# A change to a kernel

A Trainium2 kernel in Tile. Each change is traced through the code before it is run; then its result is given, and at the end why.

## The inputs

From the reference program:

~~~python
D_MODEL = 1024
BATCH = 1
SEQ = 128
DEPTH = 1
DEC_BATCH = 1
DEC_SEQ = 1024
PAST_LEN = 128
GRID_W = 64
GLA_HEADS = 4
GLA_DK = D_MODEL // 16
GLA_DV = D_MODEL // 8
GLA_LOWRANK = 16
GLA_GATE_NORM = 16.0
HGRN_HEADS = 4
HGRN_EXPAND = D_MODEL // 8
HGRN_DV = D_MODEL // 8
GLA_KW = GLA_HEADS * GLA_DK
GLA_VW = GLA_HEADS * GLA_DV
HGRN_KW = HGRN_HEADS * HGRN_EXPAND
HGRN_VW = HGRN_HEADS * HGRN_DV
IN_SIZES = (GLA_KW, GLA_KW, GLA_VW, GLA_VW, 2 * GLA_LOWRANK, HGRN_KW, 2 * HGRN_KW, HGRN_VW, HGRN_VW)
IN_WIDTH = GLA_KW * 2 + GLA_VW * 2 + 2 * GLA_LOWRANK + HGRN_KW * 3 + HGRN_VW * 2
FFN_HIDDEN = ((8 * D_MODEL // 3 + 127) // 128) * 128
CONV_W = 3
CHUNK = 16
EPS = 1e-6
kernel_name = 'hybrid_gla_hgrn2_diffusion_step'
_drawn_inputs = setup_inputs
def setup_inputs(seed: int = 0) -> dict:
    key = jax.random.key(seed)
    ks = jax.random.split(key, 24)
    n = lambda i, shape: jax.random.normal(ks[i], shape, jnp.float32)
    return {
        'x_prompt': n(0, (BATCH, SEQ, D_MODEL)),
        'x_sample': n(1, (DEC_BATCH, DEC_SEQ, D_MODEL)),
        'state_gla': 0.5 * n(2, (DEC_BATCH, DEPTH, 2, GLA_HEADS, GLA_DK, GLA_DV)),
        'state_hgrn': 0.5 * n(3, (DEC_BATCH, DEPTH, 2, HGRN_HEADS, HGRN_EXPAND, HGRN_DV)),
        'c': n(4, (DEC_BATCH, D_MODEL)),
        'c_ctx': n(5, (D_MODEL,)),
        'w_ada': 0.5 * D_MODEL ** -0.5 * n(6, (DEPTH, D_MODEL, 6 * D_MODEL)),
        'b_ada': 0.02 * n(7, (DEPTH, 6 * D_MODEL)),
        'norm1': 1.0 + 0.02 * n(8, (DEPTH, D_MODEL)),
        'norm2': 1.0 + 0.02 * n(9, (DEPTH, D_MODEL)),
        'w_in': D_MODEL ** -0.5 * n(10, (DEPTH, D_MODEL, IN_WIDTH)),
        'w_gla_up': GLA_LOWRANK ** -0.5 * n(11, (DEPTH, 2, GLA_LOWRANK, GLA_KW)),
        'b_gla': 0.1 * n(12, (DEPTH, 2, GLA_KW)),
        'hgrn_lb': 0.5 * n(13, (DEPTH + 1, 2, HGRN_KW)),
        'gla_norm': 1.0 + 0.02 * n(14, (DEPTH, GLA_DV)),
        'hgrn_norm': 1.0 + 0.02 * n(15, (DEPTH, HGRN_DV)),
        'w_out': D_MODEL ** -0.5 * n(16, (DEPTH, D_MODEL, D_MODEL)),
        'w_ffn_up': D_MODEL ** -0.5 * n(17, (DEPTH, D_MODEL, 2 * FFN_HIDDEN)),
        'ffn_conv': (CONV_W * CONV_W) ** -0.5 * n(18, (DEPTH, CONV_W, CONV_W, 2 * FFN_HIDDEN)),
        'b_ffn_conv': 0.02 * n(19, (DEPTH, 2 * FFN_HIDDEN)),
        'w_ffn_down': FFN_HIDDEN ** -0.5 * n(20, (DEPTH, FFN_HIDDEN, D_MODEL)),
        'final_norm': 1.0 + 0.02 * n(21, (D_MODEL,)),
    }
def setup_inputs(seed=0):
    import zlib
    import numpy as np
    out = dict(_drawn_inputs(seed))
    spreads = {}
    factors = {'state_gla': 8.0,
     'state_hgrn': 7.513,
     'norm2': 8.0,
     'gla_norm': 8.0,
     'hgrn_norm': 8.0,
     'b_ffn_conv': 8.0,
     'final_norm': 2.749}
    for name, (base, spread) in spreads.items():
        noise = np.random.default_rng([zlib.crc32(name.encode()), seed]).standard_normal(out[name].shape)
        drawn = base * np.exp(spread * noise) if base else spread * noise
        out[name] = __import__('jax').numpy.asarray(drawn.astype(out[name].dtype))
    for name, factor in factors.items():
        out[name] = (out[name] * factor).astype(out[name].dtype)
    return out
~~~

## The kernel

This version passes the check below. Parts that the changes do not touch are left out, as marked.

~~~python
from contextlib import ExitStack, nullcontext
from itertools import chain
import concourse.bass as bass
import concourse.tile as tile
from concourse import mybir
from concourse._compat import with_exitstack
F32 = mybir.dt.float32
F32R = mybir.dt.float32r
BF16 = mybir.dt.bfloat16
U8 = mybir.dt.uint8
AF = mybir.ActivationFunctionType
ALU = mybir.AluOpType
PSUM = bass.MemoryType.PSUM
DRAM = bass.MemoryType.DRAM
P = 128
D = 1024
# ... lines 17 to 19 left out
KT = 8
BL = 384
NHID = 22
NPAIR = 11
HID = 2816
GRID = 64
# ... lines 26 to 33 left out
def flat(t):
    n = len(t.shape)
    if n == 2:
        return t
    names = " ".join("abcdef"[: n - 1])
    return t.rearrange(f"p {names} -> p ({names})")
@with_exitstack
def kernel_body(ctx: ExitStack, tc: tile.TileContext, ins, outs, stop=None):
    nc = tc.nc
    y_prompt, y_sample, new_gla, new_hgrn = outs
    def pool(stack, name, bufs, space=None, side=None):
        kw = {} if space is None else {"space": space}
        if side is not None:
            kw["side"] = side
        return stack.enter_context(tc.tile_pool(name=name, bufs=bufs, reuse_waits="tile", **kw))
# ... lines 49 to 55 left out
    es_w = ExitStack()
# ... lines 57 to 59 left out
    dram = pool(ctx, "dram", 1, DRAM)
    masks = mixc.tile([P, 7, P], U8, name="masks")
    low_masks = mixc.tile([P, NLOW, LB], U8, name="low_masks")
    ident = const.tile([P, P], F32, name="ident")
    mhalf = const.tile([P, 1], F32, name="mhalf")
    nc.gpsimd.memset(mhalf, -0.5)
    one_c = const.tile([P, 1], F32, name="one_c")
    nc.gpsimd.memset(one_c, 1.0)
    scr_merged = [[dram.tile([P, 2, 2, BL], F32, name=f"scr_m{p}_{b}") for b in range(3)] for p in range(4)]
    scr_wo = [dram.tile([P, 2, D], F32, name=f"scr_wo{f}") for f in range(8)]
    scr_x1 = [dram.tile([P, D], F32, name=f"scr_x1_{t}") for t in range(NTILE)]
    scr_pre = [dram.tile([P, D], F32, name=f"scr_pre_{t}") for t in range(6)]
    scr_lr = [dram.tile([P, BL], F32, name=f"scr_lr{b}") for b in range(3)]
# ... lines 73 to 79 stand in the diff
    slots = {"w": [wpa], "raw": [rawp], "n": 0, "fixed": None, "raws": []}
    def turn(key):
        slots["n"] += 1
        return slots[key][slots["n"] // 2 % len(slots[key])]
    def next_raw():
        slots["raws"].append(slots["raws"].pop(0))
        return slots["raws"][-1]
    def load_w(srcs, shape, eng):
        if slots["fixed"]:
            raw = next_raw()
            hi, lo = slots["fixed"].pop(0)
            slots["fixed"].append((hi, lo))
# ... lines 92 to 105 left out
    def split_w_out(f):
        for i, t in enumerate(load_w(w_out[f * P : (f + 1) * P, :], [D], nc.gpsimd)):
            nc.gpsimd.dma_start(scr_wo[f][:, i, :], t.bitcast(F32))
    def reload_w_out(f):
        slots["n"] += 1
        wp = turn("w")
        hi = wp["h"].tile([P, D], F32R, name="wh", tag="wh")
        lo = wp["l"].tile([P, D], F32R, name="wl", tag="wl")
# ... lines 114 to 118 left out
    def w_rows(wap, r, eng):
        return load_w(wap[r * P : (r + 1) * P, :], [D], eng)
# ... lines 121 to 173 left out
    lo_t, hi_t, lo_f, hi_f = slice(0, 512), slice(512, NS), slice(0, 512), slice(512, D)
    def row(c, fs):
        return w_down[c * P : (c + 1) * P, fs]
    PRODUCTS = {
        1: lambda j: (scr_g[2 * j][:, lo_t], row(2 * j, lo_f)),
        2: lambda j: (scr_g[2 * j + 1][:, lo_t], row(2 * j + 1, lo_f)),
        3: lambda j: (scr_s[j][:, 3], row(2 * j + 1, hi_f)),
# ... lines 181 to 194 left out
    for f in range(NHID):
# ... lines 196 to 219 left out
    es_ps1 = ExitStack()
# ... lines 221 to 225 left out
    es_h = ExitStack()
    hp = pool(es_h, "h1", 48, side="right")
    es1 = ExitStack()
    pjp = pool(es1, "pj", 13)
    es0 = ExitStack()
# ... lines 231 to 239 left out
    def load_bias(gi, g):
# ... lines 241 to 243 left out
        for v in range(2):
            dst = bass.AP(t.tensor, t.offset + v * pitch, [[32 * pitch, 4], [1, 512]])
            nc.scalar.dma_start(dst, ins["b_ada"][0, gi * 2048 : (gi + 1) * 2048].rearrange("(j n) -> j n", j=4))
# ... lines 247 to 267 left out
    def ada_cols(g, js, dst):
# ... lines 269 to 271 left out
        for jj, j in enumerate(js):
            nc.vector.tensor_copy(dst[:, 4 * jj : 4 * jj + 4, :], pt[:, :, 32 * j : 32 * j + 2])
# ... lines 274 to 277 left out
    for nm, ap, n in (
        ("norm1", ins["norm1"].rearrange("o (k p) -> (o k) p", p=P), 8),
        ("norm2", ins["norm2"].rearrange("o (k p) -> (o k) p", p=P), 8),
        ("b_gla", ins["b_gla"].rearrange("o d (k p) -> (o d k) p", p=P), 4),
        ("lb", ins["hgrn_lb"].rearrange("l d (k p) -> (l d k) p", p=P), 16),
        ("gla_norm", ins["gla_norm"], 1),
# ... lines 284 to 291 left out
    def load_x(t):
        x_in[t] = (xp if t > 5 else wap_).tile([P, D], F32, name="xt", tag="xt" if t > 5 else "wa")
        nc.sync.dma_start(x_in[t], x_src(t))
    def rstd_of(sq_pool, x, tag, junk=None):
        if junk is None:
            junk = sq_pool.tile([P, D], BF16, name="junk", tag="junk" + tag, bufs=1)
        st = sq_pool.tile([P, 2], F32, name="st", tag="st" + tag, bufs=4)
        nc.scalar.activation(junk, x, AF.Square, accum_out=st[:, 0:1])
        nc.vector.tensor_scalar(st[:, 0:1], st[:, 0:1], 1.0 / D, EPS, op0=ALU.mult, op1=ALU.add)
# ... lines 301 to 306 left out
    for i in range(2):
# ... lines 308 to 310 left out
        for v in range(2):
            dst = bass.AP(t.tensor, t.offset + v * pitch, [[32 * pitch, 2], [1, 512]])
            nc.scalar.dma_start(
                dst, ins["b_ada"][0, 0:2048].rearrange("(j h n) -> h j n", j=2, h=2)[i]
# ... lines 315 to 319 left out
        for kt in range(KT):
# ... lines 321 to 349 left out
    s1 = [mixc.tile([P, 4, 2], F32, name=f"s1_{i}") for i in range(2)]
    b1 = [mixc.tile([P, 4, 2], F32, name=f"b1_{i}") for i in range(2)]
    def ada_first(i):
# ... lines 353 to 357 left out
        for v in range(2):
            nc.vector.scalar_tensor_tensor(
                s1[i][:, :, v],
# ... lines 361 to 380 left out
    def modulate(g, xns, s, b, hi, lo, psum, tpool, lo_eng, each=None, t_act=(), kts=range(KT)):
        for kt in kts:
            pool_, tag = psum[kt % len(psum)]
            pt = pool_.tile([P, BL], F32, name="x", tag=tag)
            for i in range(3):
                nc.tensor.transpose(pt[:, i * P : (i + 1) * P], xns[i][:, kt * P : (kt + 1) * P], ident)
            t = tpool.tile([P, BL], F32, name="tt", tag="tt")
            parts = [(0, BL, 1)] if g < 2 else [(0, 2 * P, 1), (2 * P, BL, 0)]
            for c0, c1, v in parts:
                if kt in t_act:
                    nc.scalar.activation(
                        t[:, c0:c1], pt[:, c0:c1], AF.Identity, scale=s(kt, v), bias=b(kt, v)
                    )
                    continue
                nc.vector.tensor_scalar(
                    t[:, c0:c1], pt[:, c0:c1], s(kt, v), b(kt, v), op0=ALU.mult, op1=ALU.add
                )
            h_, l_ = hi(kt, g), lo(kt, g)
            for (c0, c1, hp_), (_, _, lp_) in zip(h_, l_):
                nc.scalar.activation(hp_, t[:, c0:c1], AF.Copy)
                split_lo(lo_eng[kt % len(lo_eng)], lp_, t[:, c0:c1], hp_)
# ... lines 402 to 409 left out
        for kt in range(KT):
# ... lines 411 to 416 left out
    def evac(ps, nm, scale=1.0):
# ... lines 418 to 421 left out
    for g in (2, 1, 0):
# ... lines 423 to 425 left out
        xns = [x_in[t] for t in range(3 * g, 3 * g + 3)]
# ... lines 427 to 437 left out
        for i in range(2):
            if g == 2 and i == 1:
                ada_first(1)
            modulate(
                g,
                xns,
                lambda k, v: s1[k // 4][:, k % 4, v : v + 1],
# ... lines 445 to 473 left out
    es0.close()
    s2 = const.tile([P, KT, 2], F32, name="s2")
    b2 = const.tile([P, KT, 2], F32, name="b2")
    gate1, conv_c, last_head, w_late, again = {}, [], [], {}, {}
# ... lines 478 to 494 left out
        for kt in range(KT):
# ... lines 496 to 505 left out
        for kt in range(KT):
# ... lines 507 to 515 left out
    def cols_steps(into, nm, scale=1.0):
# ... lines 517 to 546 left out
    for n in range(6):
# ... lines 548 to 551 left out
        u.heads = [(0, 64), (64, P)] if u.gla else [(0, P)]
        u.q, u.k, u.f, u.bb = {}, {}, {}, {}
        u.v, u.g = [], [{} for _ in u.heads]
# ... lines 555 to 557 left out
    es_wo, es_t = ExitStack(), ExitStack()
    def fill_steps():
        es_h.close()
        late = again["late"] = pool(ctx, "late", 1, side="right")
        mh7 = late.tile([P, 3, 2, BL], F32R, name="mh7", tag="mh7")
        conv_c.append(late.tile([P, 396], F32, name="convc"))
        gate1[1] = late.tile([P, D], F32, name="gate1_1", tag="gate")
        last_head.extend(mh7[:, b] for b in range(3))
        wop = again["wo"] = pool(es_wo, "wo", 4, side="right")
        mht = pool(es_t, "mht", 3, side="right")
        mhs = pool(es_t, "mhs", 1, side="right")
        evp = pool(es_t, "ev", 2, side="right")
# ... lines 570 to 573 left out
        def load_merged(b, p):
            if p < 3:
                t = mht.tile([P, 2, 2, BL], F32R, name="mh", tag="mh")
# ... lines 577 to 584 left out
        for f in range(3, 7):
            t = wop.tile([P, 2, D], F32R, name="wo", tag="wo")
# ... lines 587 to 591 left out
        ada_cols("C", (0, 1), s2)
        for v in range(2):
            nc.vector.scalar_tensor_tensor(
                s2[:, :, v], s2[:, :, v], one_c[:, 0:1], vcol[:, col["norm2"] : col["norm2"] + 8], op0=ALU.add, op1=ALU.mult
            )
        for j in range(2):
# ... lines 598 to 600 left out
            nc.scalar.activation(gate1[1][:, j * 512 : (j + 1) * 512], pt, AF.Copy)
        gate = gate1[1]
        for b in range(2):
# ... lines 604 to 606 left out
            for i in range(3):
                t = 3 * b + i
                xs = flat(vp.tile([P, NTILE, P], F32, name="v", tag="v"))
                nc.sync.dma_start(xs[:, 0:D], x_src(t))
                ts_ = slice(i * P, (i + 1) * P)
                for half in range(2):
                    cs = slice(half * 512, (half + 1) * 512)
                    ps = ps_mm.tile([P, 512], F32, name="mm", tag="mm")
                    for f in range(7):
# ... lines 616 to 620 left out
                        if f == 6:
                            e = evp.tile([P, 512], F32, name="ev", tag="ev")
                            nc.vector.tensor_tensor(e, ps, gate[:, cs], op=ALU.mult)
# ... lines 624 to 626 left out
                if t == 0:
                    cv = ins["ffn_conv"].rearrange("o a b (k p) -> (o a b k) p", p=P)
                    cr = flat(vp.tile([P, NTILE, P], F32, name="v", tag="v"))
# ... lines 630 to 645 left out
    def part_cols(into, nm, scale=1.0):
# ... lines 647 to 649 left out
    def part_g(n):
        u = groups[n]
        for i in range(len(u.heads)):
# ... lines 653 to 659 left out
        for into, nm in ((m.f, "fj"), (m.bb, "bj"), (m.q, "qj")):
# ... lines 661 to 686 left out
    def gates(u, b):
# ... lines 688 to 723 left out
        k0 = flat(sp.tile([P, 3, P], F32, name="k0", tag="S"))
        nc.gpsimd.tensor_tensor(k0, k[:, 0, :], k[:, 1, :], op=ALU.add)
        return fb, k, k0
    def levels(u, b, fb, k, k0):
        q = u.q[b]
        Q = qp.tile([P, 2, BL], F32, name="Q", tag="Q")
        Qf_, kf_, ff_ = flat(Q), flat(k), flat(fb)
        nc.vector.tensor_tensor(Q, fb, q.unsqueeze(1).to_broadcast([P, 2, BL]), op=ALU.mult)
        S = [sp.tile([P, 3, P], F32, name="S", tag="S") for _ in u.heads]
# ... lines 733 to 743 left out
        def update(lev):
# ... lines 745 to 752 left out
            t2 = aps(ff_, 2 * h - 1, [[BL, 2], [2 * h, NB]])
            nc.vector.tensor_tensor(t2, t2, aps(ff_, h - 1, [[BL, 2], [2 * h, NB]]), op=ALU.mult)
# ... lines 755 to 765 left out
        def burst(*parts):
            widths = [LB << max(lev - NLOW, 0) for lev, _, _ in parts]
            pss = [ps_lv.tile([P, 3 * sum(widths)], F32, name="lv", tag="lv") for _ in u.heads]
# ... lines 769 to 773 left out
            with tc.high_priority(offset=BURST_AHEAD):
                for (lev, keys, src), got in zip(parts[::-1], strips[::-1]):
                    for i in range(3):
                        for j in range(P // LB):
                            js = slice(j * LB, (j + 1) * LB)
                            for ps, (r0, r1) in zip(got, u.heads):
# ... lines 780 to 827 left out
    def state_steps(u, b, k):
        tl = u.tot[b]
        for i in (2, 1, 0):
# ... lines 831 to 837 left out
            kts = ktp.tile([P, 2, P], F32, name="kt", tag="kt")
# ... lines 839 to 841 left out
            for d in need:
                for v, (r0, r1) in zip(u.v, u.heads):
# ... lines 844 to 868 left out
    def out_first(u, i, b):
        r0, r1 = u.heads[i]
# ... lines 871 to 881 left out
    def out_norm(u, po):
        on = (pjp if u is groups[5] else op_).tile([P, 3, P], F32, name="on", tag="pj" if u is groups[5] else "on")
        ss = sm.tile([P, 2, 3], F32, name="ss", tag="ss")
        for j in range(3):
            nc.scalar.activation(on[:, j, :], po[:, j, :], AF.Square, accum_out=ss[:, 0, j : j + 1])
# ... lines 887 to 891 left out
    def out_inter(u, b):
        Q = u.res[b][1]
        pos_ = [ps_o.tile([P, 3, P], F32, name="o", tag="o") for _ in u.heads]
        for j in range(2 if b == 2 else 3):
            c = 3 * b + j
            for d, st in ((1, u.stf[c]), (0, u.stb[c])):
                for po, (r0, r1) in zip(pos_, u.heads):
# ... lines 899 to 915 left out
    def out_second(u, i, b, on):
# ... lines 917 to 919 left out
        rs = flat(on)
# ... lines 921 to 925 left out
        if u is groups[2] or u is groups[4]:
            hi = flat(vp.tile([P, NTILE, P], F32R, name="hi", tag="v"))[:, 0:BL]
# ... lines 928 to 947 left out
        before = None
# ... lines 949 to 972 left out
    def ada_load(spare=False):
        if ada_todo:
            g, kt, half = ada_todo.pop(0)
            if spare:
                piece = flat(vp.tile([P, NTILE, P], F32, name="v", tag="v"))[:, 0:1024]
# ... lines 978 to 980 left out
            n0 = "ABC".index(g) * 2048
# ... lines 982 to 984 left out
    def ada_product():
        if not ada_open:
            return
        g, kt, half, piece = ada_open.pop(0)
# ... lines 989 to 999 left out
        if kt == KT - 1 and half == 1:
            modr[g] = rawp.tile([P, 512], F32, name="modr", tag="raw")
            load_bias("ABC".index(g), g)
# ... lines 1003 to 1064 left out
        while it.next is not None:
            it.step(it.next[0])
            tail += 1
            stream(GOALS[6] + REST_COLS * tail / 13, anchor["mm"])
    drain(steps)
    while ada_todo or ada_open:
        ada_load()
        ada_product()
    ran = {}
    def run(eng, fn):
        if ran.get("free"):
            return fn()
# ... lines 1077 to 1090 stand in the diff
                )
        def split(nm, place, keep):
            hi = fbp.tile([P, 512], F32R, name="up_hi", tag="fb")
            lo = fbp.tile([P, 512], F32R, name="up_lo", tag="fb") if keep else r[place].bitcast(F32R)
# ... lines 1095 to 1101 stand in the diff
        split("21", "21", True)
        in_place("22", "21", "22", ALU.add)
        split("11", "11", True)
        in_place("21", "11", "21", ALU.subtract)
        split("s3", "21", False)
        in_place("11", "22", "11", ALU.subtract)
        split("s1", "22", False)
        split("12", "12", True)
# ... lines 1110 to 1116 stand in the diff
    es_ps1.close()
    wpb = {"h": pool(es_w, "wh2", 1), "l": pool(es_w, "wl2", 1)}
    slots["w"] = [wpb]
    pos.update(end=n_out, slots=2)
    es_ps2 = ExitStack()
    ps_u = pool(es_ps2, "ps_u", 3, PSUM)
    ps_p = pool(es_ps2, "ps_p", 2, PSUM)
    es_e = ExitStack()
    acce = pool(es_e, "acce", 1, side="right")
    accs = {i: acce.tile([P, NT], F32, name=f"acc{i}") for i in (0, 2)}
    es_h2 = ExitStack()
    HB = {"h": {}, "l": {}}
    h2a = pool(es_h2, "h2a", 1, side="right")
    for nm in ("b11", "b21"):
        for x in "hl":
            HB[x][nm] = h2a.tile([P, 4, 512], F32R, name=f"{nm}{x}")
    RAW = {
        (i, j): h2a.tile([P, 4, 512], F32, name=f"rb{i}{j}", tag=f"r{i}{j}") for j in (1, 0) for i in range(2)
    }
    convc = conv_c[0]
    w_late[0] = next_w()
    es2 = ExitStack()
    xnq = pool(es2, "xn2", 1)
    xbq = pool(es2, "xb", 1)
    mbq = pool(es2, "mb", 1)
# ... lines 1142 to 1149 stand in the diff
            rr = 32 * j + v
            run("pe", lambda: mm(pt, ident[:, rr : rr + 1].to_broadcast([P, P]), modr["B"], start=True, stop=True))
            run("act", lambda: nc.scalar.activation(t[:, half * 512 : (half + 1) * 512], pt, AF.Copy))
    def scaled(kt, v, dst, src):
        if kt % 2:
            run("act", lambda: nc.scalar.activation(
                dst, src, AF.Identity, scale=s2[:, kt, v : v + 1], bias=b2[:, kt, v : v + 1]
            ))
        else:
            run("dve", lambda: nc.vector.tensor_scalar(
                dst, src, s2[:, kt, v : v + 1], b2[:, kt, v : v + 1], op0=ALU.mult, op1=ALU.add
            ))
    pieces = (slice(0, 256), slice(256, 512))
    tmp = {i: accs[i][:, 0:1024].rearrange("p (k n) -> p k n", k=4) for i in accs}
    tt = nc.vector.tensor_tensor
    def rb(i, j, n):
        return RAW[i, j][:, :, pieces[n]]
    def token_sum(out, a, b):
        run("dve", lambda: tt(out, a, b, op=ALU.subtract))
    def half_hi(nm, n, raw):
        run("act", lambda: nc.scalar.activation(HB["h"][nm][:, :, pieces[n]], raw, AF.Copy))
# ... lines 1171 to 1177 stand in the diff
        if t in X_IN:
            q = xaq if X_IN[t] == "xa" else xbq
            xts[t] = q.tile([P, D], F32, name="xt2", tag=X_IN[t])
        else:
            xts[t] = rawp.tile([P, D], F32, name="xt2", tag="raw")
        nc.sync.dma_start(xts[t], scr_pre[t] if t < 6 else x_src(t))
    def load_mh(t):
        mh = mhs_[t] = mhq.tile([P, 7, 2, P], F32R, name="mh", tag=f"mh{t % 2}")
        cs = slice((t - 6) * P, (t - 5) * P)
# ... lines 1187 to 1207 stand in the diff
        def fn():
            for i in range(3):
                last = nc.tensor.transpose(pt[:, i * P : (i + 1) * P], xns[3 * g + i][:, kt * P : (kt + 1) * P], ident)
            return last
        run("pe", fn)
    def modulate3(g, kt):
        k, kk, pt = kt // 4, kt % 4, turned[g, kt]
        if g == 0:
            scaled(kt, 1, RAW[k, 0][:, kk, 0:BL], pt)
        else:
            scaled(kt, 1, RAW[k, 0][:, kk, BL:512], pt[:, 0:P])
            scaled(kt, 1, RAW[k, 1][:, kk, 0:256], pt[:, P:BL])
    def turn2(k2):
        pt = turned[2, k2] = ps_p.tile([P, 2, 256], F32, name="x", tag="x")
        def fn():
            for h in range(2):
                kt = 2 * k2 + h
                for i in range(2):
                    last = nc.tensor.transpose(pt[:, h, i * P : (i + 1) * P], xns[6 + i][:, kt * P : (kt + 1) * P], ident)
            return last
        run("pe", fn)
    def modulate2(kt):
        scaled(kt, 1, RAW[kt // 4, 1][:, kt % 4, 256:512], turned[2, kt // 2][:, kt % 2, :])
    def turn_prompt():
        for q in range(2):
            pt = turned["p", q] = ps_p.tile([P, 4, P], F32, name="x", tag="x")
            def fn():
                for j in range(4):
                    kt = 4 * q + j
                    last = nc.tensor.transpose(pt[:, j, :], xns[8][:, kt * P : (kt + 1) * P], ident)
                return last
            run("pe", fn)
    def modulate_prompt(kt):
        scaled(kt, 0, again["p"][:, kt, :], turned["p", kt // 4][:, kt % 4, :])
    def head7(t):
        us[t] = ps_u.tile([P, D], F32, name="u", tag="u")
        ts_ = slice(t % 3 * P, (t % 3 + 1) * P)
        def fn():
            for n, (a, wi) in enumerate(((0, 0), (0, 1), (1, 0))):
                for cs in (slice(0, 512), slice(512, D)):
                    last = mm(
                        us[t][:, cs], last_head[t // 3][:, a, ts_], w_late[7][wi][:, cs], start=(n == 0), stop=(n == 2)
                    )
            return last
        run("pe", fn)
    HEADS = {6: (1, 2, 3, 4, 5, 6, 7, 0), 7: (0, 1, 2, 3, 4, 5, 6, 7), 8: (7, 3, 4, 5, 6, 1, 2, 0)}
    def heads(t, n0, n1):
        if n0 == 0:
            us[t] = ps_u.tile([P, D], F32, name="u", tag="u")
        def product(at):
            f = HEADS[t][at]
            for n, (a, wi) in enumerate(((0, 0), (0, 1), (1, 0))):
                lhs = last_head[2][:, a, (t - 6) * P : (t - 5) * P] if f == 7 else mhs_[t][:, f, a, :]
                for cs in (slice(0, 512), slice(512, D)):
                    last = mm(
                        us[t][:, cs], lhs, w_late[f][wi][:, cs], start=(at + n == 0), stop=(at == 7 and n == 2)
                    )
            return last
        for at in range(n0, n1):
            run("pe", lambda: product(at))
    load_mh(6)
    for t in range(4):
        load_xt(t)
# ... lines 1271 to 1276 left out
    square(0)
    mult(1)
    head7(4)
    stat(0)
    norm(0)
    load_xt(4)
# ... lines 1283 to 1285 left out
    square(1)
    mult(3)
    heads(6, 0, 4)
    stat(1)
    norm(1)
    load_xt(5)
    add(2)
    square(2)
    mult(4)
    stat(2)
    norm(2)
    load_xt(6)
    add(3)
    square(3)
    add(4)
    for kt in range(0, KT, 2):
        turn3(0, kt)
        turn3(0, kt + 1)
        heads(6, 4 + kt // 2, 5 + kt // 2)
        modulate3(0, kt)
        modulate3(0, kt + 1)
# ... lines 1307 to 1326 stand in the diff
    for kt in range(0, KT, 2):
        turn3(1, kt)
        turn3(1, kt + 1)
# ... lines 1330 to 1386 stand in the diff
    es_w.close()
    wup = pool(ctx, "wup", 1)
    ra = wup.tile([P, 2072], F32, name="ra")[:, 24:2072].rearrange("p (s k c) -> p s k c", s=4, k=4)
    sr = wup.tile([P, 4, 4, P], F32, name="sr")
    again["p"] = sr[:, 2:4].rearrange("p s k c -> p (s k) c")
    W = {k: wup.tile([P, 9, 4, P], F32R, name=f"wu{k}") for k in "hl"}
    es3 = ExitStack()
# ... lines 1394 to 1405 stand in the diff
            r2, r1 = [now["s1"], before22], [now["s4"], now["21"]]
            new = dict(zip(("21", "22"), r2 if x % 2 == 0 else r2[::-1]))
            new.update(zip(("11", "12"), r1 if x < 2 else r1[::-1]))
            if (new["21"] < new["11"]) == (new["22"] < new["12"]):
                new.update(s1=now["11"], s4=now["s2"], s2=now["12"], s3=now["s3"])
                yield new
    def free_slot(plan):
        return plan[-2]["22"] if len(plan) > 1 else 1
    def last_pairs(plan):
        u = plan[-1]
        free = (set(range(9)) - set(u.values())).pop()
        return [sorted(x) for x in ((u["s1"], free), (u["s4"], u["21"]), (u["11"], u["s2"]), (u["12"], u["s3"]))]
    def plan_slots(plan):
        if len(plan) == NHID:
# ... lines 1420 to 1424 left out
    SLOT = plan_slots([dict(zip(("21", "22", "11", "12", "s1", "s4", "s2", "s3"), (6, 7, 4, 0, 3, 8, 2, 5)))])
    def sorted_by_slot(c, names):
        return sorted(names, key=lambda nm: SLOT[c][nm])
    def at(c, nm):
        if nm in ("11", "12", "21", "22"):
            row = nm[0]
            return ra[:, 2 * (row == "2") + sorted_by_slot(c, (row + "1", row + "2")).index(nm)]
        return sr[:, 0 if nm == "s1" else 3 if nm == "s3" else 1 + sorted_by_slot(c, ("s4", "s2")).index(nm)]
    def load_row(c, row):
        for half in range(2):
            c0 = c * P if row == 1 else HID + c * P
            nc.sync.dma_start(
                at(c, f"{row}{half + 1}"),
                w_up[half * 512 : (half + 1) * 512, c0 : c0 + P].rearrange("(k p) c -> p k c", p=P),
            )
    def split_slots(c, names, eng, both=False):
        names = sorted_by_slot(c, names)
        ss = [SLOT[c][nm] for nm in names]
        t = ra if names[0][0] in "12" else sr
        first = {"11": 0, "12": 0, "21": 2, "22": 2, "s1": 0, "s4": 1, "s2": 1, "s3": 3}[names[0]]
        raw = flat(t[:, first : first + len(ss)])
        dims = [[1, 512]] if len(ss) == 1 else [[(ss[1] - ss[0]) * 512, 2], [1, 512]]
        hi, lo = (aps(flat(W[k]), ss[0] * 512, dims) for k in "hl")
        if len(ss) == 2:
            raw = raw.rearrange("p (s n) -> p s n", s=2)
        first = nc.scalar.activation(hi, raw, AF.Copy)
        last = split_lo(eng, lo, raw, hi)
        return (first, last) if both else last
    def weight_sums(c, eng):
        r = {nm: at(c, nm) for nm in SLOT[c]}
        eng.tensor_tensor(r["s1"], r["21"], r["22"], op=ALU.add)
        eng.tensor_tensor(r["s2"], r["s1"], r["11"], op=ALU.subtract)
        eng.tensor_tensor(r["s4"], r["12"], r["s2"], op=ALU.subtract)
        return eng.tensor_tensor(r["s3"], r["11"], r["21"], op=ALU.subtract)
    def up_product(dst, c, a, b, start, stop):
        n = 0
        for kt in range(4):
            for x, y in (("h", "h"), ("h", "l"), ("l", "h")):
                last = mm(
                    dst,
                    w_slot(c, a, x)[:, kt, :],
                    HB[y][b][:, kt, :],
                    start=(start and n == 0),
                    stop=(stop and n == 11),
                    skip_group_check=True,
                )
                n += 1
        return last
    W0 = again["late"].tile([P, 2, 2, 4, P], F32R, name="w0", tag="mh7")
    W0 = {x: W0[:, i] for i, x in enumerate("hl")}
    def w_slot(c, nm, x):
# ... lines 1476 to 1502 stand in the diff
            token_sum(tmp[n], rb(1, 1, n), rb(0, 1, n))
        new_tiles("t3", 0)
    def prompt_work():
        for kt in range(KT):
            modulate_prompt(kt)
        run("act", lambda: nc.scalar.activation(HB["h"]["p"], again["p"], AF.Copy))
        run("dve", lambda: split_lo(nc.vector, HB["l"]["p"], again["p"], HB["h"]["p"]))
# ... lines 1510 to 1516 stand in the diff
        for n in range(2):
            half_hi("t4", n, tmp[2 + n])
            half_lo("t4", n, tmp[2 + n])
    token_work()
    HB["h"]["p"] = again["late"].tile([P, KT, P], F32R, name="ph", tag="gate")
    copies = {"u2": u2p5[:, 0], "p5": u2p5[:, 1], "p1": p1_t}
    def conv_tiles(c):
        if c < 2:
            ab = (2 * c, 2 * c + 1)
        elif c % 2 == 0:
            ab = (used[c - 2][1], used[c - 1][1])
# ... lines 1528 to 1559 left out
    def conv_rows(u, ch, acc, ra=0, rb=NROW):
        wc = lambda t: convc[:, t * 44 + ch : t * 44 + ch + 1]
        bc = vcol[:, col["conv_b"] + ch : col["conv_b"] + ch + 1]
        nc.scalar.activation(
            acc[:, ra * GRID : rb * GRID], u[:, ra * GRID : rb * GRID], AF.Identity, bias=bc, scale=wc(4)
# ... lines 1565 to 1567 left out
        for dy in (-1, 0, 1):
            for dx in (-1, 0, 1):
                if dy == 0 and dx == 0:
                    continue
                r0, r1 = max(ra, -dy), min(rb, NROW - dy)
                c0, c1 = max(0, -dx), min(GRID, GRID - dx)
                o = a3[:, r0:r1, c0:c1]
                last = nc.vector.scalar_tensor_tensor(
                    o,
                    u3[:, r0 + dy : r1 + dy, c0 + dx : c1 + dx],
# ... lines 1578 to 1583 left out
    def conv_prompt(pp, ch, acc):
# ... lines 1585 to 1587 left out
        for dx in (-1, 1):
            c0, c1 = max(0, -dx), min(P, P - dx)
            o = acc[:, NS + c0 : NS + c1]
            nc.vector.scalar_tensor_tensor(
                o, pp[:, c0 + dx : c1 + dx], wc(3 + dx + 1), o, op0=ALU.mult, op1=ALU.add
            )
    u, pks = {}, {}
    def chained(fn):
        run("pe", fn)
    def copy(nm, src):
        nc.scalar.activation(copies[nm], src, AF.Copy)
    def up(c, p):
# ... lines 1600 to 1603 left out
        chained(
            {
                1: lambda: up_product(X, c, "11", "b11", True, False),
                2: lambda: up_product(Z, c, "12", "b21", True, True),
                3: lambda: up_product(Y, c, "s4", "b22", False, True),
                4: lambda: up_product(X, c, "22", "t4", False, True),
                5: lambda: up_product(Y, c, "s1", "t1", True, False),
                6: lambda: up_product(X, c, "s2", "t2", False, False),
                7: lambda: up_product(X, c, "s3", "t3", False, False),
# ... lines 1613 to 1620 left out
    def up_prompt(c, half):
        pk = pks[c]
        a, b = sorted(SLOT[c][f"{row}{half + 1}"] for row in (1, 2))
        def products():
            for kt in range(4):
                for n, (h, x) in enumerate((("h", "h"), ("h", "l"), ("l", "h"))):
                    last = mm(
                        pk,
                        HB[h]["p"][:, 4 * half + kt, :],
                        aps(flat(W[x]), a * 512 + kt * P, [[(b - a) * 512, 2], [1, P]]),
# ... lines 1631 to 1636 left out
    def prompt_columns(c):
        pp = ps_p.tile([P, 2, P], F32, name="x", tag="x")
        def turned():
# ... lines 1640 to 1642 left out
        chained(turned)
        up_first = SLOT[c]["21"] < SLOT[c]["11"]
# ... lines 1645 to 1660 left out
    for c in range(NHID + 1):
        n = c + 1 if c + 1 < NHID else None
        if c < NHID:
            acc[c] = conv_tiles(c)
            u[c] = [ps_u.tile([P, NS], F32, name="u", tag="u")]
        if c == 0:
            u[0].append(ps_u.tile([P, NS], F32, name="u", tag="u"))
            for p in (1, 2):
                up(0, p)
        if c < NHID:
            up(c, 5)
        if c == 0:
            prompt_work()
        if c > 0:
            prompt_columns(c - 1)
            up(c - 1, 4)
            second_half(c - 1)
# ... lines 1678 to 1685 stand in the diff
            up(c, 3)
            u[c].append(ps_u.tile([P, NS], F32, name="u", tag="u"))
            up(c, 1)
        pks[c] = ps_p.tile([P, 2 * P], F32, name="x", tag="x")
        if c > 0:
            up_prompt(c, 0)
        up(c, 6)
        if c == 0:
# ... lines 1694 to 1702 stand in the diff
        nc.vector.tensor_tensor(F[:, 512:NS], F[:, 512:NS], copies["u2"], op=ALU.add)
        if c == 0:
            up(c, 7)
        up_prompt(c, 1)
        if c == 0:
            late = again["late"].tile([P, 2304], F32, name="late", tag="mh7")
            ss_t = late[:, 0:2048].rearrange("p (i n) -> p i n", i=4)
# ... lines 1710 to 1726 stand in the diff
    es3.close()
    es_ps2.close()
    ps_d = [pool(ctx, f"ps_d{i}", 2, PSUM) for i in range(4)]
    ps_b, ps_c = (ps_d[1], ps_d[3]), (ps_d[0], ps_d[2])
    wpc = pool(ctx, "wh3", 1, side="right")
    slots["fixed"] = [tuple(flat(W[k][:, a : a + 2]) for k in "hl") for a, _ in last_pairs(SLOT)]
    slots["fixed"] += [tuple(wpc.tile([P, D], F32R, name=f"w{k}{i}") for k in "hl") for i in range(3)]
    slots["raws"] = [flat(t[:, 2 * i : 2 * i + 2]) for t in (ra, sr) for i in range(2)]
    slots["raws"] += [wpc.tile([P, D], F32, name=f"raw{i}") for i in range(2)]
    pos.update(end=len(seq), slots=6)
    gpp = pool(ctx, "gph", 1)
# ... lines 1738 to 1742 left out
    fn = gpp.tile([P, D], F32, name="fn")
# ... lines 1744 to 1748 left out
    def make_gates():
        for v in (1, 0):
            gate2[v] = gpp.tile([P, D], F32, name=f"gate2_{v}")
# ... lines 1752 to 1757 left out
    g_ph = gpp.tile([P, NHID, P], F32R, name="g_ph")
    g_pl = gpp.tile([P, NHID, P], F32R, name="g_pl")
    ys, sq = {}, {}
    def split_prompt():
        for c0 in range(0, NHID, 8):
            n = min(8, NHID - c0)
            raw = next_raw()[:, 0 : n * P].rearrange("p (c t) -> p c t", c=n)
            for i in range(n):
                nc.sync.dma_start(raw[:, i, :], scr_g[c0 + i][:, NS:NT])
            cs = slice(c0, c0 + n)
            nc.scalar.activation(g_ph[:, cs], raw, AF.Copy)
            split_lo(nc.vector, g_pl[:, cs], raw, g_ph[:, cs])
    def load_y(t):
        ys[t] = yp.tile([P, D], F32, name=f"y{t}", tag=f"y{4 if t == 8 else t}")
# ... lines 1772 to 1779 left out
    def square(t, half):
        junk = ep.tile([P, 512], BF16, name="junk2", tag="junk2")
        nc.scalar.activation(junk, ys[t][:, HF[half]], AF.Square, accum_out=sq[t][:, half : half + 1])
    def finish(t, first):
        y, q = ys[t], sq[t]
        last = 1 - first
        nc.vector.tensor_scalar(q[:, 2:3], q[:, first : first + 1], 1.0 / D, EPS, op0=ALU.mult, op1=ALU.add)
        nc.vector.scalar_tensor_tensor(
            q[:, 2:3], q[:, last : last + 1], 1.0 / D, q[:, 2:3], op0=ALU.mult, op1=ALU.add
# ... lines 1789 to 1797 left out
    def load_norm():
        with tc.issue_after(anchor["load"].ins):
            nc.sync.dma_start(fn, ins["final_norm"].rearrange("(o d) -> o d", o=1).to_broadcast([P, D]))
# ... lines 1801 to 1830 left out
    def with_copy(t, half, src, into, op):
        def done(i):
# ... lines 1833 to 1835 left out
            square(t + i, half)
# ... lines 1837 to 1840 left out
    product(yb, True, True, with_copy(0, 0, yb, p1, ALU.add), beside=beside)
# ... lines 1842 to 1844 left out
    for c in range(NHID):
# ... lines 1846 to 1848 left out
        for n, (a, w) in enumerate(((g_ph, hi), (g_ph, lo), (g_pl, hi))):
            for half in range(2):
                mm(yb[half], a[:, c, :], w[:, HF[half]], start=(c == 0 and n == 0), stop=(c == NHID - 1 and n == 2))
    for half in range(2):
        add_gated(8, half, yb[half])
        square(8, half)
# ... lines 1855 to 1861 left out
    def last_tokens(i):
        add_gated(4 + i, 0, xb[i])
        square(4 + i, 0)
        finish(4 + i, 1)
    product(xb, False, True, last_tokens)
    def first_tokens(i):
        add_gated(i, 1, yb[i])
        square(i, 1)
# ... lines 1870 to 1905 left out
def kernel(**inputs):
    import numpy as np
    import concourse.bacc as bacc
    from concourse.bass_utils import run_bass_kernel_spmd as run
# ... lines 1910 to 1914 left out
    r = run(nc, [{f"in_{n}_dram": a for n, a in arrays.items()}], core_ids=[0])
    return tuple(r.results[0][f"out_{i}_dram"] for i in range(len(_OUTS)))
~~~

## The check

Each version is built for the chip and then run in the instruction-level simulator with its race detector on. The run must end, and the outputs must be finite and agree with the reference within bounds. A version can fail by a data race, a semaphore race, a deadlock, NaN or inf, wrong values, a read of memory that it has not written, or a refusal by the build. The simulator fills memory that was never written with NaN and refuses most reads of bytes that still belong to an earlier tile. Tile gives a tile its slot at its first write; tiles of one tag take their slots in the order in which the code first writes them, while other ready work may be reordered; a deadlock over slots is found when the kernel is built.

## Change 1, to the kernel above

~~~diff
--- before.py
+++ after.py
@@ -73,7 +73,7 @@
     scr_mod = {g: dram.tile([P, 512], F32, name=f"scr_mod{g}") for g in "BC"}
     scr_g = [dram.tile([P, NT], F32, name=f"scr_g{c}") for c in range(NHID)]
     scr_s = [dram.tile([P, 4, 512], F32, name=f"scr_s{j}") for j in range(NPAIR)]
-    scr_up = [dram.tile([P, 8, 512], F32, name=f"scr_up{x}") for x in "hl"]
+    scr_up = [[dram.tile([P, 8, 512], F32, name=f"scr_up{c}{x}") for x in "hl"] for c in range(2)]
     scr_t = [dram.tile([NPAIR, P, 512], F32, name=f"scr_t{i}") for i in range(4)]
     def x_src(t):
         return ins["x_prompt"][0] if t == 8 else ins["x_sample"][0, t * P : (t + 1) * P, :]
@@ -1077,14 +1077,14 @@
         with tc.issue_after(ran[eng].ins) if eng in ran else nullcontext():
             ran[eng] = fn()
     UP0 = ("11", "12", "21", "22", "s1", "s2", "s4", "s3")
-    def prepare_up():
+    def prepare_up(c):
         r = {}
         for row in (1, 2):
             t = rawp.tile([P, 2, 512], F32, name="up0", tag="raw")
             for half in range(2):
                 nm = f"{row}{half + 1}"
                 r[nm] = t[:, half]
-                c0 = (row - 1) * HID
+                c0 = (row - 1) * HID + c * P
                 nc.sync.dma_start(
                     r[nm].rearrange("p (k c) -> p k c", k=4),
                     w_up[half * 512 : (half + 1) * 512, c0 : c0 + P].rearrange("(k p) c -> p k c", p=P),
@@ -1095,7 +1095,7 @@
             run("act", lambda: nc.scalar.activation(hi, r[place], AF.Copy))
             run("dve", lambda: split_lo(nc.vector, lo, r[place], hi))
             for i, t in enumerate((hi, lo)):
-                nc.gpsimd.dma_start(scr_up[i][:, UP0.index(nm)], t.bitcast(F32))
+                nc.gpsimd.dma_start(scr_up[c][i][:, UP0.index(nm)], t.bitcast(F32))
         def in_place(to, a, b, op):
             run("dve", lambda: nc.vector.tensor_tensor(r[to], r[a], r[b], op=op))
         split("22", "22", True)
@@ -1110,7 +1110,8 @@
         in_place("12", "12", "11", ALU.subtract)
         split("s2", "11", False)
         split("s4", "12", False)
-    prepare_up()
+    for c in range(2):
+        prepare_up(c)
     es1.close()
     es_t.close()
     modr.clear()
@@ -1142,8 +1143,9 @@
     modr["B"] = mbq.tile([P, 704], F32, name="modrB")[:, 0:512]
     nc.sync.dma_start(modr["B"], scr_mod["B"])
     xaq = pool(es2, "xa", 1)
-    x4q = pool(es2, "x4", 1)
-    mhq = pool(es2, "mh", 1)
+    es2b = ExitStack()
+    x4q = pool(es2b, "x4", 1)
+    mhq = pool(es2b, "mh", 1)
     def gate_bc(t, js, v):
         for half, j in enumerate(js):
             pt = ps_p.tile([P, 512], F32, name="x", tag="x")
@@ -1171,7 +1173,7 @@
     def half_lo(nm, n, raw):
         hi, lo = HB["h"][nm][:, :, pieces[n]], HB["l"][nm][:, :, pieces[n]]
         run("dve", lambda: split_lo(nc.vector, lo, raw, hi))
-    us, xts, xns, sts, mhs_, turned = {}, {}, {}, {}, {}, {}
+    us, xts, xns, sts, mhs_, turned, gated = {}, {}, {}, {}, {}, {}, {}
     X_IN = {2: "xa", 3: "xb", 6: "xa", 7: "xb", 8: "xa"}
     X_OUT = ["n0", "n1", "n2", "n3", "n4", "n2", "n0", "n1", "n3"]
     def load_xt(t):
@@ -1187,21 +1189,26 @@
         for p in range(4):
             n = 2 if p < 3 else 1
             nc.sync.dma_start(mh[:, 2 * p : 2 * p + n].bitcast(F32), scr_merged[p][2][:, 0:n, :, cs])
-    def mult(t):
+    def new_xn(t):
         q = {"n3": xaq, "n4": x4q}.get(X_OUT[t], xnq)
         xns[t] = q.tile([P, D], F32, name="xn2", tag=X_OUT[t])
-        run("dve", lambda: tt(xns[t], us[t], gate1[0 if t == 8 else 1], op=ALU.mult))
+        return xns[t]
+    def mult(t):
+        gated[t] = us[t] if t > 4 else new_xn(t)
+        run("dve", lambda: tt(gated[t], us[t], gate1[0 if t == 8 else 1], op=ALU.mult))
     def add(t):
-        run("dve", lambda: tt(xts[t], xns[t], xts[t], op=ALU.add))
+        run("dve", lambda: tt(xts[t], gated[t], xts[t], op=ALU.add))
         nc.gpsimd.dma_start(scr_x1[t], xts[t])
     def square(t):
         sts[t] = accs[0][:, 1024 + 2 * t : 1026 + 2 * t]
-        run("act", lambda: nc.scalar.activation(xns[t], xts[t], AF.Square, accum_out=sts[t][:, 0:1]))
+        run("act", lambda: nc.scalar.activation(gated[t], xts[t], AF.Square, accum_out=sts[t][:, 0:1]))
     def stat(t):
         st = sts[t]
         run("dve", lambda: nc.vector.tensor_scalar(st[:, 0:1], st[:, 0:1], 1.0 / D, EPS, op0=ALU.mult, op1=ALU.add))
         nc.gpsimd.tensor_tensor(st[:, 1:2], st[:, 0:1], mhalf[:, 0:1], op=ALU.pow)
     def norm(t):
+        if t > 4:
+            new_xn(t)
         run("act", lambda: nc.scalar.activation(xns[t], xts[t], AF.Copy, scale=sts[t][:, 1:2]))
     def turn3(g, kt):
         pt = turned[g, kt] = ps_p.tile([P, BL], F32, name="x", tag="x")
@@ -1307,20 +1314,18 @@
         if kt == 0:
             stat(3)
             norm(3)
+            mult(5)
         if kt == 2:
             square(4)
+            add(5)
         if kt == 4:
             stat(4)
             norm(4)
-    mult(5)
-    add(5)
-    square(5)
+            square(5)
     stat(5)
+    norm(5)
     half_hi("b11", 0, rb(0, 0, 0))
-    norm(5)
-    half_lo("b11", 0, rb(0, 0, 0))
     half_hi("b21", 0, rb(1, 0, 0))
-    half_lo("b21", 0, rb(1, 0, 0))
     load_mh(8)
     load_xt(7)
     heads(7, 0, 2)
@@ -1330,57 +1335,71 @@
         heads(7, 2 + kt // 2, 3 + kt // 2)
         for k in range(2):
             modulate3(1, kt + k)
-        if kt == 0:
+        if kt == 2:
+            half_lo("b11", 0, rb(0, 0, 0))
+        if kt == 4:
             mult(6)
             add(6)
             square(6)
-        if kt == 2:
-            stat(6)
-            norm(6)
-            load_xt(8)
     heads(7, 6, 8)
-    token_sum(tmp[0], rb(0, 1, 0), rb(0, 0, 0))
+    stat(6)
+    norm(6)
+    load_xt(8)
+    half_lo("b21", 0, rb(1, 0, 0))
     half_hi("b11", 1, rb(0, 0, 1))
-    token_sum(tmp[2], rb(1, 1, 0), tmp[0])
-    half_hi("b21", 1, rb(1, 0, 1))
-    half_lo("b11", 1, rb(0, 0, 1))
-    half_lo("b21", 1, rb(1, 0, 1))
     mult(7)
     add(7)
     square(7)
+    token_sum(tmp[0], rb(0, 1, 0), rb(0, 0, 0))
+    half_hi("b21", 1, rb(1, 0, 1))
     stat(7)
     norm(7)
-    heads(8, 0, 5)
+    token_sum(tmp[2], rb(1, 1, 0), tmp[0])
+    half_lo("b11", 1, rb(0, 0, 1))
+    half_lo("b21", 1, rb(1, 0, 1))
+    heads(8, 0, 4)
     wot = again["wo"]
     for nm in ("b22", "t2"):
         for x in "hl":
             HB[x][nm] = wot.tile([P, 4, 512], F32R, name=f"{nm}{x}", tag="wo")
+    gate1[0] = again["late"].tile([P, D], F32, name="gate1_0", tag="gate")
+    gate_bc(gate1[0], (0, 1), 0)
     half_hi("b22", 0, rb(1, 1, 0))
     half_lo("b22", 0, rb(1, 1, 0))
+    heads(8, 4, 5)
     turn2(0)
     turn2(1)
-    heads(8, 5, 6)
-    turn2(2)
-    turn2(3)
-    heads(8, 6, 8)
+    heads(8, 5, 7)
     modulate2(0)
     modulate2(1)
     modulate2(2)
     modulate2(3)
+    turn2(2)
+    turn2(3)
+    heads(8, 7, 8)
     half_hi("t2", 0, tmp[2])
-    half_lo("t2", 0, tmp[2])
+    token_sum(rb(0, 0, 1), rb(0, 1, 1), rb(0, 0, 1))
     modulate2(4)
     modulate2(5)
     modulate2(6)
     modulate2(7)
-    gate1[0] = again["late"].tile([P, D], F32, name="gate1_0", tag="gate")
-    gate_bc(gate1[0], (0, 1), 0)
-    ran["free"] = True
+    es2b.close()
+    es_t1 = ExitStack()
+    h2t1 = pool(es_t1, "h2t1", 1, side="right")
+    p1_t = h2t1.tile([P, 512], F32, name="cp1")
+    for x in "hl":
+        HB[x]["t1"] = h2t1.tile([P, 4, 512], F32R, name=f"t1{x}")
     mult(8)
     add(8)
+    half_hi("t1", 0, tmp[0])
+    half_hi("t1", 1, rb(0, 0, 1))
     square(8)
+    half_lo("t1", 0, tmp[0])
     stat(8)
+    half_lo("t1", 1, rb(0, 0, 1))
+    half_hi("b22", 1, rb(1, 1, 1))
     norm(8)
+    ran["free"] = True
     turn_prompt()
     ran["free"] = False
     es2.close()
@@ -1394,12 +1413,9 @@
     accp = pool(es3, "acc", 1)
     accs.update({i: accp.tile([P, NT], F32, name=f"acc{i}") for i in (1, 3)})
     tmp.update({i: accs[i][:, 0:1024].rearrange("p (k n) -> p k n", k=4) for i in (1, 3)})
-    h2t = pool(es_h2, "h2t", 1, side="right")
+    h2t = pool(es_t1, "h2t", 1, side="right")
     u2p5 = h2t.tile([P, 2, 512], F32, name="u2p5")
     HB["l"]["p"] = h2t.tile([P, KT, P], F32R, name="pl")
-    p1_t = h2t.tile([P, 512], F32, name="cp1")
-    for x in "hl":
-        HB[x]["t1"] = h2t.tile([P, 4, 512], F32R, name=f"t1{x}")
     gs = {}
     def next_slots(now, before22):
         for x in range(4):
@@ -1476,27 +1492,29 @@
         if c == 0 and nm[0] == "1":
             return W0[x][:, int(nm[1]) - 1]
         return W[x][:, SLOT[c][nm]]
-    def load_first(dst, nm):
+    def load_first(c, nm, dst=None):
         for i, x in enumerate("hl"):
-            nc.sync.dma_start(flat(dst[x]).bitcast(F32), scr_up[i][:, UP0.index(nm)])
+            to = dst[x] if dst else W[x][:, SLOT[c][nm]]
+            nc.sync.dma_start(flat(to).bitcast(F32), scr_up[c][i][:, UP0.index(nm)])
+    def next_weights(c, names):
+        if c == 1:
+            for nm in names:
+                load_first(c, nm)
+        else:
+            split_slots(c, names, nc.gpsimd)
     for nm in ("11", "12"):
-        load_first({x: W0[x][:, int(nm[1]) - 1] for x in "hl"}, nm)
-    load_row(1, 2)
-    load_row(1, 1)
+        load_first(0, nm, {x: w_slot(0, nm, x) for x in "hl"})
     for nm in ("s1", "s2", "s4", "22", "21", "11", "s3", "12"):
-        load_first({x: W[x][:, SLOT[0][nm]] for x in "hl"}, nm)
+        load_first(0, nm)
+    load_row(2, 2)
+    load_row(2, 1)
     def new_tiles(nm, i):
         for x, j in (("h", 0), ("l", 1)):
             HB[x][nm] = h2a.tile([P, 4, 512], F32R, name=f"{nm}{x}", tag=f"r{i}{j}")
     def token_work():
-        token_sum(tmp[1], rb(0, 1, 1), rb(0, 0, 1))
-        token_sum(tmp[3], rb(1, 1, 1), tmp[1])
+        token_sum(tmp[3], rb(1, 1, 1), rb(0, 0, 1))
         half_hi("t2", 1, tmp[3])
-        half_hi("t1", 0, tmp[0])
-        half_hi("t1", 1, tmp[1])
-        half_lo("t1", 0, tmp[0])
-        half_lo("t1", 1, tmp[1])
-        half_hi("b22", 1, rb(1, 1, 1))
+        half_lo("t2", 0, tmp[2])
         half_lo("t2", 1, tmp[3])
         half_lo("b22", 1, rb(1, 1, 1))
         for n in range(2):
@@ -1510,7 +1528,6 @@
         for n in range(2):
             half_hi("t3", n, tmp[n])
             half_lo("t3", n, tmp[n])
-        run("dve", lambda: weight_sums(1, nc.vector))
         for n in range(2):
             token_sum(tmp[2 + n], rb(1, 0, n), tmp[2 + n])
         new_tiles("t4", 1)
@@ -1678,8 +1695,8 @@
         if c == NHID:
             break
         if n:
-            split_slots(n, ("21", "22"), nc.gpsimd)
-            if n + 1 < NHID:
+            next_weights(n, ("21", "22"))
+            if 2 < n + 1 < NHID:
                 load_row(n + 1, 2)
         if c > 0:
             up(c, 2)
@@ -1694,9 +1711,9 @@
             up(c, 3)
             up_prompt(c, 0)
         if n:
-            split_slots(n, ("s1",), nc.gpsimd)
-            split_slots(n, ("11", "12"), nc.gpsimd)
-            if n + 1 < NHID:
+            next_weights(n, ("s1",))
+            next_weights(n, ("11", "12"))
+            if 2 < n + 1 < NHID:
                 load_row(n + 1, 1)
         F, S = u[c]
         nc.vector.tensor_tensor(F[:, 0:512], F[:, 0:512], copies["p1"], op=ALU.add)
@@ -1710,17 +1727,18 @@
             pt_t = late[:, 2048:2304]
         nc.scalar.activation(pt_t, pks[c], AF.Copy)
         if c > 0 and n:
-            split_slots(n, ("s2", "s4"), nc.gpsimd)
+            next_weights(n, ("s2", "s4"))
         if c > 0:
             up(c, 7)
         nc.vector.tensor_tensor(S[:, 512:NS], S[:, 0:512], copies["p5"], op=ALU.add)
         anchor["conv"] = conv_rows(F, c, acc[c][0])
         if c == 0:
-            split_slots(n, ("s2", "s4"), nc.gpsimd)
+            next_weights(n, ("s2", "s4"))
         if n:
-            split_slots(n, ("s3",), nc.gpsimd)
+            next_weights(n, ("s3",))
             if n + 1 < NHID:
                 weight_sums(n + 1, nc.gpsimd)
+    es_t1.close()
     es_h2.close()
     es_e.close()
     es_wo.close()
~~~

### Trace

**1. Inventory, in diff order.**
- `scr_up` becomes two sets of two DRAM tiles, indexed `[c][i]`.
- `prepare_up(c)` offsets its columns by `c * P` and runs for c = 0 and 1, using tags "raw" and "fb".
- `x4q` and `mhq` move to a new stack, `es2b`.
- `gated` is added. For t > 4, `mult`, `add` and `square` use PSUM tile `us[t]`, and `norm` creates `xns[t]`.
- `mult(5)`, `add(5)`, `square(5)` enter the first modulate loop. The group 6 and 7 steps, `half_lo`s, `gate_bc`, `turn2` and `heads(8)` are reordered.
- One `token_sum` now writes `rb(0, 0, 1)` in place. `es2b.close()` is followed by right-side pool `h2t1`, holding `p1_t` and t1.
- `h2t` shrinks and moves to `es_t1`.
- `load_first(c, nm, dst)` and `next_weights` are new. Initial rows are those of c = 2, and `weight_sums(1)` and the c = 0 `load_row` calls go.
- `es_t1.close()` is added before `es_h2.close()`.

**2. Second `prepare_up`.** With c = 1, `c0` is 128 for row 1 and 2944 for row 2, both within a row of 2·2816. Each call takes two raw tiles, with at least four fb tiles over its splits. Do names from c = 0 leak into c = 1? `r = {}` is rebuilt, and every `r[nm]` gets a DMA before `split("22", …)`. Each raw slot is taken again only after the last splits and stores of its own c = 0 tile, which precede in the code. The depths of rawp and fbp are not printed, but the second call holds the same number live as the first. All eight UP0 names are split, so `scr_up[1]` is fully written.

**3. Operand legality of the PSUM route.** `tt(gated[t], us[t], gate1…)` has one PSUM input, one SBUF input and an F32 PSUM output. The Trainium skill's PSUM page allows VectorE one PSUM tensor input and 4-byte writes, so this is legal. `add` reads `us[t]` and SBUF `xts[t]`. `square` reads SBUF and writes F32 to PSUM from ScalarE, with `accum_out` in SBUF; that is legal too. `mult` maps each element onto itself, and PSUM cannot use the split-half two-port mode. Each `us` tile is 4096 bytes, two whole banks, so no neighbour shares a bank and the dependencies on the tile order PE, DVE and ACT.

**4. Does the longer life of `us` starve ps_u (3 slots)?** The `head7(5)` call lies in unprinted lines. Taking the order 3, 4, 5, 6, 7, 8: us[6] needs us[3], released by `mult(3)`, printed before `heads(6, 0, 4)`. us[7] needs us[4], released by `mult(4)`. us[8] needs us[5], now held until `square(5)` at kt == 4 of the first loop, well before `heads(8, 0, 4)`. The two u[0] tiles at the start reuse us[6] and us[7], released by `square(6)` and `square(7)`. No cycle appears.

**5. `xns` slots.** xns[5], tag n2, is first written by `norm(5)` after the first loop, so the last `turn3(0, 7)` read of xns[2] precedes it. xns[6] (n0) and xns[7] (n1) are written after the second loop, while their predecessors were last read in the first. xns[8] (n3) follows xns[3], last read by `turn3(1, 7)`. For t ≤ 4, `mult` still creates the tile. `load_xt(8)` takes tag xa from xts[6], whose last read, `norm(6)`, is the line before. us[6] is complete before `mult(6)`, because `heads(6, 7, 8)` runs at kt = 6 of the first loop.

**6. Group "wo".** The four slots hold f = 3..6. `HEADS[8]` is (7,3,4,5,6,…), so `heads(8, 0, 4)` consumes 7, 3, 4, 5 and f = 6 is still live when `half_hi("b22", 0…)` and its `half_lo` are written. Could this lock? b22h and b22l need two slots, and three are free on PE progress alone. t2h comes after `heads(8, 7, 8)`, and t2l comes in `token_work`. `heads(8, 4, 5)` depends on neither b22 write. This closes.

**7. `gate1[0]` and ps_p.** `gate1[0]` shares tag "gate" with `gate1[1]`, last read by `mult(7)`, which precedes `gate_bc`. Its reader `mult(8)` follows, and `HB["h"]["p"]` takes the slot afterwards. ps_p has two slots: two gate tiles follow the last group-1 transposes, then turn2(0) and turn2(1). `modulate2(0..3)` frees those before turn2(2) and turn2(3), and `modulate2(4..7)` frees them for `turn_prompt`. ACT and DVE chains place every consumer ahead of the PE step that needs its slot.

**8. Token values.** tmp[0] = RAW01 − RAW00 on piece 0, written after the second loop. tmp[2] = RAW11 − tmp[0]. The in-place `token_sum(rb(0, 0, 1), rb(0, 1, 1), rb(0, 0, 1))` needs columns 256:512 of RAW[0,1], which `modulate2(0..3)` writes just before. It destroys b11 piece 1, but `half_hi("b11", 1…)` and `half_lo("b11", 1…)` come earlier in the code. Its readers are t1 piece 1 and `token_sum(tmp[3], rb(1, 1, 1), rb(0, 0, 1))`, the old value of tmp[1]. Does anything still want the old tmp[1]? The next loop rewrites `tmp[n]` from rb(1,1) − rb(0,1). t3 takes r00 and r01 only after those reads. t4 uses rb(1, 0, n), untouched, and tmp[2] after `half_lo("t2", 0…)`. All of t1, t2 and b22, pieces 0 and 1, high and low, are written once.

**9. Space for `h2t1`.** Closing `es2b` frees the left top: x4 is 4096 bytes, mh is two tags of 7·2·128·4 = 7168, in all 18432. `h2t1` needs 2048 + 2·8192 = 18432, exactly equal, and each size is a multiple of 32. The last reads of the freed tiles are `turn3(1, …)` and `heads(8, 7, 8)`, before the close; per-tile waits cover the t1 writes. Later h2t1 + h2t hold what the old h2t held. On the right, the top of the stack is acce, h2a, h2t1, h2t, and the closes run es_t1, es_h2, es_e in reverse order.

**10. The t = 8 tail.** `mult(8)` through `norm(8)` are now chained. ACT: t1 highs, square, b22 high, norm. DVE: mult, add, t1 low 0, stat, t1 low 1. The pow on gpsimd sits between stat and norm and waits on neither chain's later items. No circle.

**11. Weights of c = 1.** `next_weights(1, …)` loads the same names at the same code points where `split_slots(1, …)` wrote: 21/22, s1, 11/12, s2/s4, s3, all eight. Destinations are `W[x][:, SLOT[1][nm]]`, one slot each, so overwrites of c = 0 slots meet the same preceding products. Source `scr_up[1][i][:, UP0.index(nm)]` is [P,512] against a flat [P,512]. `w_slot` is defined before its new use and returns W0 halves for "11" and "12".

**12. Raw rows.** ra gets c = 2 at the start. At c = 0, `2 < n + 1` is 2 < 2, so no load occurs; `weight_sums(2)` ends that trip. At c = 1, n = 2, splits read ra and sr, then row 3 loads. At c = 20, n = 21 and no load occurs. sr[:, 2:4] doubles as `again["p"]`, but `weight_sums(2)` follows `prompt_work`. With `weight_sums(1)` gone, sr has no reader for c = 1, since `next_weights` uses DRAM.

**13. Weighing.** No fault was met. The riskiest access is the in-place write of `rb(0, 0, 1)`, closed by the earlier `half_lo("b11", 1, rb(0, 0, 1))`. Next is the 18432-byte fit, closed by equal sums. Unprinted pool depths leave a small remainder. The forecast is a pass.

Verdict before the run: it passes the check (chance of passing: 85 in 100).

### Result

The version passed the check.

## Why change 1 passed

A near version read memory that it had not written, or went out of bounds:

~~~text
RuntimeError: Attempt to read data for sbuf tensor wuh_10350 (id: 1024) accessed memory that's potentially conflicting with
  - wl_9581 (line 113, id: 944)
~~~

From that version to this one:

~~~diff
--- before.py
+++ after.py
@@ -1493,7 +1493,8 @@
             return W0[x][:, int(nm[1]) - 1]
         return W[x][:, SLOT[c][nm]]
-    def load_first(c, nm):
+    def load_first(c, nm, dst=None):
         for i, x in enumerate("hl"):
-            nc.sync.dma_start(flat(w_slot(c, nm, x)).bitcast(F32), scr_up[c][i][:, UP0.index(nm)])
+            to = dst[x] if dst else W[x][:, SLOT[c][nm]]
+            nc.sync.dma_start(flat(to).bitcast(F32), scr_up[c][i][:, UP0.index(nm)])
     def next_weights(c, names):
         if c == 1:
@@ -1502,5 +1503,7 @@
         else:
             split_slots(c, names, nc.gpsimd)
-    for nm in ("11", "12", "s1", "s2", "s4", "22", "21", "s3"):
+    for nm in ("11", "12"):
+        load_first(0, nm, {x: w_slot(0, nm, x) for x in "hl"})
+    for nm in ("s1", "s2", "s4", "22", "21", "11", "s3", "12"):
         load_first(0, nm)
     load_row(2, 2)
~~~

The weights of c = 0 under "11" and "12" have two readers. `up_product` goes through `w_slot`, which for `c == 0 and nm[0] == "1"` returns `W0`. `up_prompt` bypasses it: `aps(flat(W[x]), a * 512 + kt * P, …)` with `a, b = sorted(SLOT[c][…])` reads `W` itself. By `SLOT[0]`, half 0 reads slots 4 ("11") and 6 ("21"); half 1 reads slots 0 ("12") and 7 ("22"). So "11" and "12" must be in both places.

The version keeps that. The first loop passes `w_slot(0, nm, x)` as `dst`; the second, over all eight names including "11" and "12", falls back to `W[x][:, SLOT[c][nm]]`.

The near version loaded each name once, always through `w_slot`, so slots 4 and 0 had no writer before `up_prompt(0, …)`. The message says a read of `wuh_10350` met bytes of `wl_9581`, a tile named as in the earlier weight pools. It names no reading instruction, but the only tiles of `W` that the repair adds writes to are slots 4 and 0, and the printed reader of those slots at c = 0 is `up_prompt`. The rule comes from the check: most reads of bytes that still belong to an earlier tile are refused.

On a chip. No chip run of this version is shown, and a pass in the simulator leaves that open.

The trace in hindsight. The forecast was right, but no step tested the place where the near version broke. Step 11 checked the eight loads for c = 1 and noted that `w_slot` "returns W0 halves for "11" and "12"". It did not ask who fills slots 4 and 0 of `W` for c = 0, nor that `up_prompt` reads `W` directly. Step 2 left the depths of rawp and fbp open, and step 4 assumed `head7(5)` in left-out lines; the pass settles both for the build and the simulator. It also settles the 18432-byte fit of step 9 and the in-place `token_sum` of step 8 there.

To carry over. When a load is routed through a helper that redirects some names to another tile, list every reader of the original tile that bypasses the helper, and check that each slot it reads still has a writer.
